# A change to a kernel

A Trainium2 kernel in Tile for eight cores. Each change is traced through the code before it is run; then its result is given, and at the end why.

## The inputs

From the reference program:

~~~python
D_MODEL = 1024
BATCH = 1
SEQ = 256
DEPTH = 1
HEAD_DIM = 64
N_HEADS_NA = 8
N_HEADS_DIL = 8
D_NA = N_HEADS_NA * HEAD_DIM
D_DIL = N_HEADS_DIL * HEAD_DIM
D_MIX = D_NA + D_DIL
GRID_W = 64
NA_ROWS_MAX = 8
NA_COLS = 16
DIL_CONFIGS = ((128, 1), (512, 4), (2048, 16))
Q_BLOCK = 128
PEER_HEADS = 8
PEER_NKEYS = 128
PEER_N = PEER_NKEYS * PEER_NKEYS
PEER_DKEY = 256
PEER_TOPK = 16
PEER_TOKEN_BLOCK = 128
EPS = 1e-6
kernel_name = "hybrid_na_dilated_peer_block"
_drawn_inputs = setup_float32
def setup_float32(seed: int = 0) -> dict:
    key = jax.random.key(0)
    ks = jax.random.split(key, 16)
    f32 = jnp.float32
    L, D = DEPTH, D_MODEL
    def nrm(k, shape, std):
        return jax.random.normal(k, shape, f32) * std
    return {
        "x": nrm(ks[0], (BATCH, SEQ, D), 1.0),
        "c": nrm(ks[1], (BATCH, D), 1.0),
        "ada_w": nrm(ks[2], (L, D, 6 * D), 0.5 * D ** -0.5),
        "ada_b": nrm(ks[3], (L, 6 * D), 0.01),
        "norm1_g": 1.0 + nrm(ks[4], (L, D), 0.02),
        "w_in": nrm(ks[5], (L, D, 3 * D_MIX), D ** -0.5),
        "na_rpb": nrm(ks[6], (L, N_HEADS_NA, 2 * NA_ROWS_MAX - 1, 2 * NA_COLS - 1), 0.1),
        "out_norm_na_g": 1.0 + nrm(ks[7], (L, D_NA), 0.02),
        "out_norm_dil_g": 1.0 + nrm(ks[8], (L, D_DIL), 0.02),
        "w_out": nrm(ks[9], (L, D_MIX, D), D_MIX ** -0.5),
        "norm2_g": 1.0 + nrm(ks[10], (L, D), 0.02),
        "peer_wq": nrm(ks[11], (L, D, PEER_HEADS * PEER_DKEY), D ** -0.5),
        "peer_subkeys": nrm(ks[12], (L, 2, PEER_NKEYS, PEER_DKEY // 2), (PEER_DKEY // 2) ** -0.5),
        "peer_u": nrm(ks[13], (L, PEER_N, D), D ** -0.5),
        "peer_v": nrm(ks[14], (L, PEER_N, D), 1.0),
        "final_g": 1.0 + nrm(ks[15], (D,), 0.02),
    }
def setup_float32(seed=0):
    import zlib
    import numpy as np
    out = dict(_drawn_inputs(seed))
    spreads = {}
    factors = {'norm1_g': 4.169,
     'na_rpb': 2.865,
     'out_norm_na_g': 69.623,
     'out_norm_dil_g': 71.765,
     'final_g': 23.04,
     'norm2_g': 17.964}
    for name, (base, spread) in spreads.items():
        noise = np.random.default_rng([zlib.crc32(name.encode()), seed]).standard_normal(out[name].shape)
        drawn = base * np.exp(spread * noise) if base else spread * noise
        out[name] = __import__('jax').numpy.asarray(drawn.astype(out[name].dtype))
    for name, factor in factors.items():
        out[name] = (out[name] * factor).astype(out[name].dtype)
    return out
def setup_inputs():
    return {k: jnp.asarray(v).astype(jnp.bfloat16) for k, v in setup_float32(0).items()}
~~~

## The kernel

This version passes the check below. Parts that the changes do not touch are left out, as marked.

~~~python
from contextlib import ExitStack
import numpy as np
import ml_dtypes
import concourse.bass as bass
import concourse.tile as tile
from concourse import mybir
F32 = mybir.dt.float32
F16 = mybir.dt.float16
BF16 = mybir.dt.bfloat16
I32 = mybir.dt.int32
U16 = mybir.dt.uint16
AF = mybir.ActivationFunctionType
OP = mybir.AluOpType
AX = mybir.AxisListType
GROUPS = [list(range(8))]
NEG = -1.0e30
EPS = 1e-6
DIL_SCALE = 64.0
def input_shard_spec():
    eight = ("core_a", "core_b", "hbm")
    return {
        "c": (None, eight),
        "ada_w": (None, eight, None),
        "na_rpb": (None, eight, None, None),
        "peer_wq": (None, None, eight),
        "out_norm_na_g": (None, eight),
        "out_norm_dil_g": (None, eight),
    }
def _bias_table():
# ... lines 30 to 32 left out
    mult = (dist <= 64) * 1.0 + (dist % 4 == 0) + (dist % 16 == 0)
# ... lines 34 to 40 left out
    ok = (kc[None, :] >= c0[:, None]) & (kc[None, :] < c0[:, None] + 16)
    na = np.broadcast_to(np.where(ok, 0.0, NEG).astype(bf).view(np.uint16), (8, 128, 64))
    me = np.broadcast_to(np.eye(8).astype(bf).view(np.uint16)[:, None, :], (8, 128, 8))
    return np.ascontiguousarray(np.concatenate([dil, na, me], axis=2)).reshape(1024, 584)
def kernel(tc, ins, outs):
    nc = tc.nc
# ... lines 47 to 50 left out
    ET = mybir.EngineType
    def after(inst, dep, why="bulk load behind an exchange"):
        tc.add_manual_dep(inst.ins, dep.ins.name,
                          mybir.DependencyInfo(mybir.DependencyClass.Sync, mybir.DependencyReason.DATA), reason=why)
        return inst
    with ExitStack() as st:
        cst = st.enter_context(tc.sbuf_pool(name="cst", bufs=1))
        big = st.enter_context(tc.sbuf_pool(name="big", bufs=1))
        wk = st.enter_context(tc.sbuf_pool(name="wk", bufs=1))
        rot = st.enter_context(tc.sbuf_pool(name="rot", bufs=2))
        upl = st.enter_context(tc.sbuf_pool(name="upl", bufs=5))
        pst = st.enter_context(tc.psum_pool(name="pst", bufs=2))
        psm = st.enter_context(tc.psum_pool(name="psm", bufs=2))
        psg = st.enter_context(tc.psum_pool(name="psg", bufs=2))
        st.enter_context(tc.manual_schedule(engines={ET.PE, ET.Activation, ET.DVE, ET.SP}))
        def exchange(dst, src, **pat):
            with tc.collective(replica_groups=GROUPS, shared_outs=[dst], sems=1) as cc:
                (recv,) = cc.sems
                inc = cc.remote_dma_broadcast_einops(dst, src, remote_sem=recv, **pat)
                cc.wait_inc(recv, inc, acquire=[dst])
        def exchanges(items):
            with tc.collective(replica_groups=GROUPS, shared_outs=[i[0] for i in items], sems=len(items)) as cc:
                incs = [cc.remote_dma_broadcast_einops(d, x, remote_sem=sem, **pat)
                        for (d, x, pat), sem in zip(items, cc.sems)]
                for (d, x, pat), sem, inc in zip(items, cc.sems, incs):
                    cc.wait_inc(sem, inc, acquire=[d])
        s.preload_act_table_set("natural_log_exp_and_others")
        ct = cst.tile([128, 1], BF16, name="ct")
        sy.dma_start(out=ct[:], in_=ins["c"].rearrange("o p -> p o"))
        adaw = big.tile([128, 6144], BF16, name="adaw", tag="adaw")
        adsrc = ins["ada_w"][0]
        sy.dma_start(out=adaw[:, 0:2048], in_=adsrc[:, 0:2048])
        xa = big.tile([128, 2, 1024], BF16, name="xa", tag="r1")
        for b in range(2):
            sy.dma_start(out=xa[:, b, :], in_=ins["x"][0][128 * b:128 * b + 128, :])
        vrow = cst.tile([56, 128], BF16, name="vrow")
        sy.dma_start(out=vrow[0:48, :], in_=ins["ada_b"].rearrange("o (k p) -> (o k) p", p=128))
        sy.dma_start(out=vrow[48:56, :], in_=ins["norm1_g"].rearrange("o (k p) -> (o k) p", p=128))
        win = big.tile([128, 8, 6, 64], BF16, name="win", tag="r3")
        wsrc = ins["w_in"].rearrange("o (k p) (c n) -> p (o k) c n", p=128, n=512)
        def load_win(a):
            return [sy.dma_start(out=win[:, :, 2 * a + b, :], in_=wsrc[:, :, 3 * b + a, bass.ds(pid * 64, 64)])
                    for b in range(2)]
        win_q = load_win(0)
        xc = cst.tile([128, 2, 128], BF16, name="xc")
        dif = cst.tile([128, 128], I32, name="dif")
        g.iota(dif[:], pattern=[[1, 128]], base=0, channel_multiplier=-1)
        sumi = cst.tile([128, 128], I32, name="sumi")
        g.iota(sumi[:], pattern=[[1, 128]], base=0, channel_multiplier=1)
        zero = cst.tile([128, 256], BF16, name="zero")
        v.memset(zero[:], 0.0)
        def warm(n, pool=psg, tag="g"):
            wp = pool.tile([128, 256], F32, name="wp", tag=tag)
            for _ in range(n):
                pe.matmul(wp[:], lhsT=zero[:, 0:128], rhs=zero[:], start=True, stop=True)
        warm(6)
        identb = cst.tile([128, 128], BF16, name="identb")
        v.tensor_scalar(out=identb[:], in0=dif[:], scalar1=0, scalar2=None, op0=OP.is_equal)
        ident16 = cst.tile([128, 128], F16, name="ident16")
        v.tensor_copy(out=ident16[:], in_=identb[:])
        ones = cst.tile([128, 128], BF16, name="ones")
        v.memset(ones[:], 1.0 / 1024)
        epst = cst.tile([128, 1], F32, name="epst")
        v.memset(epst[:], EPS)
        ident64 = cst.tile([128, 128], F16, name="ident64")
        v.tensor_scalar(out=ident64[:], in0=ident16[:], scalar1=DIL_SCALE, scalar2=None, op0=OP.mult)
        vrowB = cst.tile([16, 128], BF16, name="vrowB")
        g.dma_start(out=vrowB[0:8, :], in_=ins["norm2_g"].rearrange("o (k p) -> (o k) p", p=128))
        g.dma_start(out=vrowB[8:16, :], in_=ins["final_g"].rearrange("(k p) -> k p", p=128))
        og = cst.tile([128, 1], BF16, name="og")
        g.dma_start(out=og[0:64, :], in_=ins["out_norm_na_g"].rearrange("o p -> p o"))
        g.dma_start(out=og[64:128, :], in_=ins["out_norm_dil_g"].rearrange("o p -> p o"))
        par = cst.tile([16, 128], I32, name="par")
        g.iota(par[:], pattern=[[0, 128]], base=0, channel_multiplier=1)
        iota7 = cst.tile([128, 128], I32, name="iota7")
        g.iota(iota7[:], pattern=[[1, 128]], base=0, channel_multiplier=0)
        code = cst.tile([128, 78], I32, name="code")
# ... lines 128 to 130 left out
        iotaA = cst.tile([128, 16, 16], F16, name="iotaA")
        g.iota(iotaA[:], pattern=[[1, 16], [0, 16]], base=0, channel_multiplier=0,
               allow_small_or_imprecise_dtypes=True)
        sg = cst.tile([128, 1], F32, name="sg")
        v.tensor_scalar(out=sg[:], in0=ct[:], scalar1=-1.0, scalar2=80.0, op0=OP.mult, op1=OP.min)
        s.activation(out=sg[:], in_=sg[:], func=AF.Exp)
        v.tensor_scalar(out=sg[:], in0=sg[:], scalar1=1.0, scalar2=None, op0=OP.add)
        v.reciprocal(out=sg[:], in_=sg[:])
        sc16 = cst.tile([128, 1], F16, name="sc16")
        v.tensor_tensor(out=sc16[:], in0=sg[:], in1=ct[:], op=OP.mult)
        def rpow(dst, ss):
            t = rot.tile(list(ss.shape), F32, name="lnt")
            s.activation(out=t[:], in_=ss, func=AF.Ln, bias=epst[0:ss.shape[0], :])
            s.activation(out=dst, in_=t[:], func=AF.Exp, scale=-0.5)
        def over_t(ap, n=8):
            return ap.unsqueeze(2).broadcast_to([128, n, 32])
        def over_k(ap, n=8):
            return ap.unsqueeze(1).broadcast_to([128, n, 32])
        warm(6, pst, "t")
        ssx = cst.tile([128, 2, 2], F32, name="ssx")
        ss1 = cst.tile([128, 2], F32, name="ss1")
        r0 = cst.tile([128, 2], F32, name="r0")
        diag = wk.tile([128, 2, 128], F16, name="diag")
        def modulate(lo, n, act=False):
            ps = psm.tile([128, n], F32, name="mps", tag="m")
            for f in range(n):
                fc = 128 * (lo + f)
                pe.matmul(ps[:, f:f + 1], lhsT=adaw[:, fc:fc + 128], rhs=sc16[:], start=True, stop=True)
            mine = wk.tile([128, n], F32, name="mymod%d" % lo)
            got = s.activation(out=mine[:], in_=ps[:], func=AF.Copy) if act else v.tensor_copy(out=mine[:], in_=ps[:])
            parts = wk.tile([128, 8, n], F32, name="mod8_%d" % lo)
            return got, parts, (parts[:], mine[:], dict(repeat="R p f -> S p R f"))
        def mod_sum(dst, parts, lo, n):
            v.tensor_reduce(out=dst, in_=parts[:].rearrange("p r f -> p f r"), axis=AX.X, op=OP.add)
            return v.tensor_tensor(out=dst, in0=dst, in1=vec[:, lo:lo + n], op=OP.add)
        got_my, parts1, m_exchange = modulate(0, 16)
        exchanges([m_exchange])
        junk = big.tile([128, 2, 1024], BF16, name="junk", tag="wout")
        for b in range(2):
            s.activation(out=junk[:, b, 0:512], in_=xa[:, b, 0:512], func=AF.Square, accum_out=ssx[:, b, 0:1])
            v.scalar_tensor_tensor(out=junk[:, b, 512:1024], in0=xa[:, b, 512:1024], scalar=1.0, in1=xa[:, b, 512:1024],
                                   op0=OP.mult, op1=OP.mult, accum_out=ssx[:, b, 1:2])
        vec = cst.tile([128, 72], F32, name="vec")
        vps = pst.tile([128, 56], BF16, name="vps", tag="t")
        warm(6, psm, "m")
        pe.transpose(vps[:], vrow[:], identb[0:56, 0:56])
        warm(5, psm, "m")
        v.tensor_tensor(out=ss1[:], in0=ssx[:, :, 0], in1=ssx[:, :, 1], op=OP.add)
        s.activation(out=ss1[:], in_=ss1[:], func=AF.Ln, bias=epst[:], scale=1.0 / 1024)
        s.activation(out=r0[:], in_=ss1[:], func=AF.Exp, scale=-0.5)
        modA = cst.tile([128, 16], F32, name="modA")
        v.tensor_copy(out=vec[:, 0:56], in_=vps[:])
        for b in range(2):
            v.tensor_scalar(out=diag[:, b, :], in0=identb[:], scalar1=r0[:, b:b + 1], scalar2=None, op0=OP.mult)
        mod_sum(modA[:], parts1, 0, 16)
        A1 = cst.tile([128, 8], F32, name="A1")
        v.scalar_tensor_tensor(out=A1[:], in0=modA[:, 8:16], scalar=1.0, in1=vec[:, 48:56], op0=OP.add, op1=OP.mult)
        xTp = [(psm if j % 2 == 0 else psg).tile([128, 2, 256], F32, name="xTp%d" % j, tag="s" if j % 2 == 0 else "g")
               for j in range(4)]
        CK = (0, 2, 1, 3, 4, 6, 5, 7)
        for k in CK:
            for b in range(2):
                pe.matmul(xTp[k // 2][:, k % 2, 128 * b:128 * b + 128], lhsT=xa[:, b, 128 * k:128 * k + 128],
                          rhs=diag[:, b, :], start=True, stop=True)
        rpb = cst.tile([128, 6, 64], BF16, name="rpb")
        rh = ins["na_rpb"].rearrange("a b c d -> (a b c d)")
# ... lines 197 to 201 left out
        bias = big.tile([128, 584], U16, name="bias", tag="bias")
# ... lines 203 to 205 left out
        namask = bias[:, 512:576].bitcast(BF16)
        myhot = bias[:, 576:584].bitcast(BF16)
        sy.dma_start(out=adaw[:, 2048:5120], in_=adsrc[:, 2048:5120])
        sy.dma_start(out=xc[:], in_=ins["x"][0][:, bass.ds(pid * 128, 128)].rearrange("(b p) d -> p b d", p=128))
        wcol = cst.tile([128, 8, 128], BF16, name="wcol")
        wo = ins["w_out"].rearrange("o (h k p) n -> h p (o k) n", h=2, p=64)
        for h in range(2):
            sy.dma_start(out=wcol[64 * h:64 * h + 64, :, :], in_=wo[h][:, :, bass.ds(pid * 128, 128)])
        hT = big.tile([128, 8, 256], F16, name="hT", tag="r2")
        for k in CK:
            i = xTp[k // 2][:, k % 2, :]
            if (k // 2) % 2 == 0:
                hT_inst = v.tensor_scalar(out=hT[:, k, :], in0=i, scalar1=A1[:, k:k + 1], scalar2=modA[:, k:k + 1],
                                          op0=OP.mult, op1=OP.add)
            else:
                s.activation(out=hT[:, k, :], in_=i, func=AF.Identity, scale=A1[:, k:k + 1], bias=modA[:, k:k + 1])
        v.tensor_scalar(out=sumi[:], in0=sumi[:], scalar1=127, scalar2=None, op0=OP.bitwise_and)
        flip = cst.tile([128, 128], BF16, name="flip")
        v.tensor_scalar(out=flip[:], in0=sumi[:], scalar1=63, scalar2=None, op0=OP.is_equal)
        blk = cst.tile([128, 2], BF16, name="blk")
        v.memset(blk[:, 0:2], 0.0)
        v.memset(blk[0:64, 0:1], 1.0 / 512)
        v.memset(blk[64:128, 1:2], 1.0 / 512)
        iotaT = cst.tile([128, 128, 16], F16, name="iotaT")
        iota_inst = g.iota(iotaT[:], pattern=[[1, 128], [0, 16]], base=0, channel_multiplier=0,
               allow_small_or_imprecise_dtypes=True)
        tc.add_manual_dep(iota_inst.ins, hT_inst.ins.name,
                          mybir.DependencyInfo(mybir.DependencyClass.NoSync, mybir.DependencyReason.DATA),
                          reason="not ahead of the exchanges")
        sps = [[(psm if h == 0 else psg).tile([128, 256], F32, name="sp%d%d" % (h, b), tag="s" if h == 0 else "g")
                for b in range(2)] for h in range(2)]
        pps = [psm.tile([128, 256], F32, name="pp%d" % j, tag="m") for j in range(2)]
        qk = [wk.tile([128, 256], F16, name="qk%d" % j) for j in range(2)]
        vv = wk.tile([128, 2, 128], F16, name="vv")
        oT = wk.tile([128, 256], F16, name="oT")
        def project(j):
            for k in CK:
                pe.matmul(pps[j][:], lhsT=win[:, k, 2 * j:2 * j + 2, :].rearrange("p a b -> p (a b)"), rhs=hT[:, k, :],
                          start=(k == CK[0]), stop=(k == CK[7]))
            if j == 0:
                s.activation(out=qk[0][:], in_=pps[0][:], func=AF.Copy, scale=0.125)
            else:
                v.tensor_copy(out=qk[1][:], in_=pps[1][:])
        v_evac = [pst.tile([128, 128], F32, name="ppv", tag="t") for _ in range(2)]
        def project_v(b):
            for k in range(8):
                pe.matmul(v_evac[b][:], lhsT=hT[:, k, 128 * b:128 * b + 128],
                          rhs=win[:, k, 4:6, :].rearrange("p a b -> p (a b)"), start=(k == 0), stop=(k == 7))
        rpbm = cst.tile([128, 6, 64], BF16, name="rpbm")
        v.tensor_tensor(out=rpbm[:], in0=rpb[:], in1=namask.unsqueeze(1).broadcast_to([128, 6, 64]), op=OP.add)
        project(0)
        project(1)
        for b in range(2):
            pe.matmul(sps[1][b][:], lhsT=ident64[:], rhs=dilb[:, b, :], start=True, stop=False)
        for b in range(2):
            pe.matmul(sps[0][b][:], lhsT=flip[:], rhs=rpbm[:, 2 - 2 * b:6 - 2 * b, :].rearrange("p a b -> p (a b)"),
                      start=True, stop=False)
        for h in (1, 0):
            for b in range(2):
                pe.matmul(sps[h][b][:], lhsT=qk[0][64 * h:64 * h + 64, 128 * b:128 * b + 128],
                          rhs=qk[1][64 * h:64 * h + 64, :], start=False, stop=True)
        for b in range(2):
            project_v(b)
        ps_, sms = {}, {}
        for h in (1, 0):
            for b in range(2):
                mx = wk.tile([128, 1], F32, name="mx%d%d" % (h, b))
                v.tensor_reduce(out=mx[:], in_=sps[h][b][:], axis=AX.X, op=OP.max, negate=True)
                p = wk.tile([128, 256], F16, name="p%d%d" % (h, b))
                sm = wk.tile([128, 1], F32, name="sm%d%d" % (h, b))
                s.activation(out=p[:], in_=sps[h][b][:], func=AF.Exp, bias=mx[:], accum_out=sm[:])
                ps_[h, b], sms[h, b] = p, sm
        ptps = {}
        def recip(h, b):
            v.reciprocal(out=sms[h, b][:], in_=sms[h, b][:])
        def scale_p(h, b):
            p = ps_[h, b]
            v.tensor_scalar(out=p[:], in0=p[:], scalar1=sms[h, b][:], scalar2=None, op0=OP.mult)
        recip(1, 0)
        recip(1, 1)
# ... lines 286 to 293 left out
        for h in (1, 0):
            ptps[h] = pst.tile([128, 2, 256], F16, name="ptp", tag="t")
# ... lines 296 to 298 left out
        pTs = [wk.tile([128, 2, 256], F16, name="pT%d" % h) for h in range(2)]
        s.activation(out=pTs[1][:], in_=ptps[1][:], func=AF.Copy)
        v.tensor_copy(out=pTs[0][:], in_=ptps[0][:])
        ops = psm.tile([128, 256], F32, name="ops", tag="s")
        _, parts2, m2_exchange = modulate(16, 24, True)
        vpsB = psm.tile([128, 16], BF16, name="vpsB", tag="m")
        pe.transpose(vpsB[:], vrowB[:], identb[0:16, 0:16])
        for h in (1, 0):
            for kb in range(2):
                pe.matmul(ops[64 * h:64 * h + 64, :], lhsT=vv[:, kb, 64 * h:64 * h + 64], rhs=pTs[h][:, kb, :],
                          start=(kb == 0), stop=(kb == 1))
        warm(3)
        ogf = cst.tile([128, 1], F32, name="ogf")
        v.tensor_copy(out=ogf[:], in_=og[:])
        v.tensor_scalar(out=oT[:], in0=ops[:], scalar1=ogf[:], scalar2=None, op0=OP.mult)
        sqo = wk.tile([128, 256], BF16, name="sqo")
        s.activation(out=sqo[:], in_=ops[:], func=AF.Square)
        ssp = psm.tile([2, 256], F32, name="ssp", tag="m")
        pe.matmul(ssp[:], lhsT=blk[:], rhs=sqo[:], start=True, stop=True)
        ssb = wk.tile([2, 256], BF16, name="ssb")
        v.tensor_copy(out=ssb[:], in_=ssp[:])
        oall = big.tile([128, 8, 256], F16, name="oall", tag="r0")
        ss16 = wk.tile([16, 256], BF16, name="ss16")
        exchanges([m2_exchange, (oall[:], oT[:], dict(repeat="R p f -> S p R f")),
                   (ss16[:], ssb[:], dict(repeat="R p f -> S (R p) f"))])
        wq = big.tile([128, 8, 256], BF16, name="wq", tag="wq")
        sy.dma_start(out=wq[:], in_=ins["peer_wq"].rearrange("o (k p) n -> p (o k) n", p=128))
        subk = cst.tile([128, 2, 128], BF16, name="subk")
        sy.dma_start(out=subk[:], in_=ins["peer_subkeys"].rearrange("o q n d -> n (o q) d"))
        Uq = [upl.tile([128, 4, 1024], BF16, name="uq") for _ in range(4)]
        us = ins["peer_u"].rearrange("o (a b) d -> a (o b) d", a=128)
        vs = ins["peer_v"].rearrange("o (a b) d -> a (o b) d", a=128)
        bulk = []
        def load_rows(dst, src, il, dep=None):
            d = sy.dma_start(out=dst[:, il % 4, :], in_=src[:, bass.ds(pid * 16 + il, 1), :])
            if dep is not None:
                after(d, dep)
            if len(bulk) >= 3:
                after(d, bulk[-3], "paced bulk load")
            bulk.append(d)
        for il in range(4):
            load_rows(Uq[il // 4], us, il)
        v.tensor_copy(out=vec[:, 56:72], in_=vpsB[:])
        xcp = pst.tile([128, 2, 128], BF16, name="xcp", tag="t")
        for b in range(2):
            pe.transpose(xcp[:, b, :], xc[:, b, :], identb[:])
        xcT = wk.tile([128, 256], BF16, name="xcT")
        v.tensor_copy(out=xcT[:], in_=xcp[:].rearrange("p b t -> p (b t)"))
        sel = cst.tile([16, 2, 128], BF16, name="sel")
        v.tensor_scalar(out=par[:], in0=par[:], scalar1=1, scalar2=None, op0=OP.bitwise_and)
        for h in range(2):
            v.tensor_scalar(out=sel[:, h, :], in0=par[:], scalar1=h, scalar2=None, op0=OP.is_equal)
        one8 = cst.tile([8, 128], BF16, name="one8")
        got_o = v.memset(one8[:], 1.0)
        for il in range(4, 9):
            load_rows(Uq[il // 4], us, il, got_o if il == 4 else None)
        modB = cst.tile([128, 24], F32, name="modB")
        mod_sum(modB[:], parts2, 16, 24)
        G1, SH2, SC2 = modB[:, 0:8], modB[:, 8:16], modB[:, 16:24]
        mine2 = wk.tile([128, 2, 8], F32, name="mine2")
        A2 = mine2[:, 1, :]
        v.scalar_tensor_tensor(out=A2, in0=SC2, scalar=1.0, in1=vec[:, 56:64], op0=OP.add, op1=OP.mult)
        v.tensor_copy(out=mine2[:, 0, :], in_=G1)
        v.tensor_tensor(out=mine2[:], in0=mine2[:], in1=myhot.unsqueeze(1).broadcast_to([128, 2, 8]), op=OP.mult)
        own2 = cst.tile([128, 2], F32, name="own2")
        v.tensor_reduce(out=own2[:], in_=mine2[:], axis=AX.X, op=OP.add)
        h2n = wk.tile([128, 8, 264], F16, name="h2n")
        v.tensor_copy(out=h2n[:, :, 256], in_=SH2)
        UT = big.tile([128, 16, 8, 128], BF16, name="UT")
        gl = big.tile([128, 16, 256], F16, name="gl")
        done_t = [0]
        Vq = []
        def load_v(i):
            t = upl.tile([128, 4, 1024], BF16, name="uq")
            for il in range(4 * i, 4 * i + 4):
                load_rows(t, vs, il)
            Vq.append(t)
        wide = [True]
        uts = []
        def u_transposes_pe(il):
            done_t[0] = il + 1
            for hf in range(2):
                pool, tag = (psg, "g") if wide[0] and il % 2 else (pst, "t")
                ut = pool.tile([128, 4, 128], BF16, name="ut", tag=tag)
                for c in range(4):
                    cc_ = 4 * hf + c
                    pe.transpose(ut[:, c, :], Uq[il // 4][:, il % 4, 128 * cc_:128 * cc_ + 128], identb[:])
                uts.append((il, hf, ut))
        def u_evac(ev):
            for e in ev:
                il, hf, ut = uts.pop(0)
                if e == "v":
                    v.tensor_copy(out=UT[:, il, 4 * hf:4 * hf + 4, :], in_=ut[:])
                else:
                    s.activation(out=UT[:, il, 4 * hf:4 * hf + 4, :], in_=ut[:], func=AF.Copy)
                if hf and il % 4 == 3 and il // 4 < 3:
                    late_v.append(il // 4 + 1)
        def u_transposes(ev, upto):
            while done_t[0] < upto:
                u_transposes_pe(done_t[0])
                u_evac(ev)
        late_v = []
        u_transposes("ss", 1)
        warm(2, psm, "s")
        yps = [psm.tile([128, 256], F32, name="yps%d" % h, tag="s") for h in range(2)]
        rps = [psm.tile([128, 256], F32, name="rps%d" % h, tag="m") for h in range(2)]
        for h in range(2):
            pe.matmul(rps[h][:], lhsT=sel[:, h, :], rhs=ss16[:], start=True, stop=True)
        for k in range(8):
            for h in range(2):
                sl = slice(64 * h, 64 * h + 64)
                pe.matmul(yps[h][:], lhsT=wcol[sl, k, :], rhs=oall[sl, k, :], start=(k == 0), stop=(k == 7))
        r1 = wk.tile([128, 2, 256], F32, name="r1", tag="w2a")
        for h in range(2):
            rpow(r1[:, h, :], rps[h][:])
        x2 = wk.tile([128, 256], F32, name="x2")
        for h in range(2):
            v.scalar_tensor_tensor(out=r1[:, h, :], in0=yps[h][:], scalar=own2[:, 0:1], in1=r1[:, h, :],
                                   op0=OP.mult, op1=OP.mult)
            v.tensor_tensor(out=x2[:], in0=r1[:, h, :], in1=xcT[:] if h == 0 else x2[:], op=OP.add)
        h2o = wk.tile([128, 256], F16, name="h2o")
        sq2 = wk.tile([128, 256], BF16, name="sq2")
        v.tensor_tensor(out=sq2[:], in0=x2[:], in1=x2[:], op=OP.mult)
        u_transposes("ss", 3)
        s.activation(out=h2o[:], in_=x2[:], func=AF.Copy, scale=own2[:, 1:2])
        u_transposes_pe(3)
        ss2p = psm.tile([1, 256], F32, name="ss2p", tag="m")
        pe.matmul(ss2p[:], lhsT=ones[:, 0:1], rhs=sq2[:], start=True, stop=True)
        ss2b = wk.tile([1, 256], BF16, name="ss2b")
        got_h = v.tensor_copy(out=ss2b[:], in_=ss2p[:])
        h2T = big.tile([128, 8, 256], F16, name="h2T", tag="r1")
        u_evac("sv")
        ss8 = wk.tile([8, 256], BF16, name="ss8")
        xnew = wk.tile([128, 8, 32], F32, name="xnew")
        exchanges([(h2T[:], h2o[:], dict(repeat="R p f -> S p R f")),
                   (ss8[:], ss2b[:], dict(repeat="R p f -> S (R p) f")),
                   (xnew[:], x2[:], dict(rearrange="R p (S t) -> S p R t"))])
        for il in range(9, 16):
            load_rows(Uq[il // 4], us, il, got_h if il == 9 else None)
        sy.dma_start(out=adaw[:, 5120:6144], in_=adsrc[:, 5120:6144])
        def a_block(il):
            ap_ = psm.tile([128, 257], F32, name="ap", tag="m")
            for c in range(8):
                pe.matmul(ap_[:], lhsT=UT[:, il, c, :], rhs=h2n[:, c, 0:257], start=(c == 0), stop=(c == 7))
            ub = rot.tile([128, 1], F32, name="ub")
            s.activation(out=ub[:], in_=ap_[:, 256:257], func=AF.Copy)
            s.activation(out=gl[:, il, :], in_=ap_[:, 0:256], func=AF.Gelu, bias=ub[:])
        load_v(0)
        skT = cst.tile([128, 2, 128], BF16, name="skT")
        skp = pst.tile([128, 2, 128], BF16, name="skp", tag="t")
        for q in range(2):
            pe.transpose(skp[:, q, :], subk[:, q, :], identb[:])
        v.tensor_copy(out=skT[:], in_=skp[:])
        qbp = psg.tile([128, 2], F32, name="qbp", tag="g")
        for q in range(2):
            for c in range(8):
                pe.matmul(qbp[:, q:q + 1], lhsT=wq[:, c, 128 * q:128 * q + 128], rhs=h2n[:, c, 256:257],
                          start=(c == 0), stop=(c == 7))
        qb = cst.tile([128, 2], F32, name="qb")
        v.tensor_copy(out=qb[:], in_=qbp[:])
        u_transposes("sv", 6)
        r2 = wk.tile([128, 256], F16, name="r2")
        r2p = psm.tile([128, 256], F32, name="r2p", tag="m")
        pe.matmul(r2p[:], lhsT=one8[:], rhs=ss8[:], start=True, stop=True)
        rpow(r2[:], r2p[:])
        s.preload_act_table_set("gelu_and_others")
        qT = wk.tile([128, 2, 256], F16, name="qT")
        qf = wk.tile([128, 2, 256], F32, name="qf", tag="w2b")
        for q in range(2):
            pp = psm.tile([128, 256], F32, name="pq", tag="s")
            for c in range(8):
                pe.matmul(pp[:], lhsT=wq[:, c, 128 * q:128 * q + 128], rhs=h2T[:, c, :], start=(c == 0), stop=(c == 7))
            o = qT[:, q, :].rearrange("p (h r t) -> p r h t", h=2, r=8)
            v.tensor_tensor(out=qf[:, q, :], in0=pp[:], in1=r2[:], op=OP.mult)
            v.tensor_scalar(out=o, in0=qf[:, q, :].rearrange("p (r h t) -> p r h t", h=2, t=16), scalar1=qb[:, q:q + 1],
                            scalar2=None, op0=OP.add)
        g.tensor_tensor(out=h2n[:, 5:8, 0:256], in0=h2T[:, 5:8, :], in1=r2[:].unsqueeze(1).broadcast_to([128, 3, 256]),
                        op=OP.mult)
        v.tensor_tensor(out=h2n[:, 0:5, 0:256], in0=h2T[:, 0:5, :], in1=r2[:].unsqueeze(1).broadcast_to([128, 5, 256]),
                        op=OP.mult)
        u_transposes("ss", 8)
        wide[0] = False
        scp = psm.tile([128, 2, 2, 128], F32, name="scp", tag="s")
        for q in range(2):
            for b in range(2):
                pe.matmul(scp[:, q, b, :], lhsT=qT[:, q, 128 * b:128 * b + 128], rhs=skT[:, q, :], start=True, stop=True)
        ge = wk.tile([128, 2, 16], F32, name="ge")
        def route():
            scs = wk.tile([128, 4, 128], I32, name="scs", tag="w2c")
            v.scalar_tensor_tensor(out=scs[:], in0=scp[:].rearrange("p q b n -> p (q b) n").bitcast(I32), scalar=-128,
                                   in1=iota7[:].unsqueeze(1).broadcast_to([128, 4, 128]),
                                   op0=OP.bitwise_and, op1=OP.bitwise_or)
            top = wk.tile([128, 2, 2, 16], F32, name="top")
            topf = top[:].rearrange("p q b a -> p (q b) a")
            x0 = scs[:].bitcast(F32)
            x1 = wk.tile([128, 4, 128], F32, name="x1", tag="w2a")
# ... lines 495 to 500 left out
            tix = wk.tile([128, 4, 16], I32, name="tix")
            v.tensor_scalar(out=tix[:], in0=topf.bitcast(I32), scalar1=127, scalar2=None, op0=OP.bitwise_and)
            tixb = wk.tile([128, 4, 16, 16], F16, name="tixb", tag="w2d")
            g.tensor_copy(out=tixb[:], in_=tix[:].unsqueeze(3).broadcast_to([128, 4, 16, 16]))
            cand = wk.tile([128, 2, 78], F32, name="cand")
            for (o, a0, na, nb) in ((0, 0, 2, 16), (32, 2, 2, 5), (42, 4, 12, 3)):
                v.tensor_tensor(out=cand[:, :, o:o + na * nb].rearrange("p b (x y) -> p b x y", y=nb),
                                in0=top[:, 0, :, a0:a0 + na].unsqueeze(3).broadcast_to([128, 2, na, nb]),
                                in1=top[:, 1, :, 0:nb].unsqueeze(2).broadcast_to([128, 2, na, nb]), op=OP.add)
            ci = cand[:].bitcast(I32)
            v.scalar_tensor_tensor(out=ci, in0=ci, scalar=-256, in1=code[:].unsqueeze(1).broadcast_to([128, 2, 78]),
                                   op0=OP.bitwise_and, op1=OP.bitwise_or)
            best = wk.tile([128, 2, 16], F32, name="best")
            c1 = wk.tile([128, 2, 78], F32, name="c1")
# ... lines 515 to 518 left out
            for b in range(2):
                v.max(out=best[:, b, 8:16], in_=c1[:, b])
            v.tensor_tensor(out=ge[:], in0=best[:], in1=best[:, :, 0:1].broadcast_to([128, 2, 16]), op=OP.subtract)
            pa = wk.tile([128, 2, 2, 16], I32, name="pa")
            bi = best[:].bitcast(I32)
            v.tensor_scalar(out=pa[:, 0], in0=bi, scalar1=4, scalar2=15, op0=OP.logical_shift_right,
                            op1=OP.bitwise_and)
            v.tensor_scalar(out=pa[:, 1], in0=bi, scalar1=15, scalar2=None, op0=OP.bitwise_and)
            paf = wk.tile([128, 4, 16], F16, name="paf")
            v.tensor_copy(out=paf[:], in_=pa[:].rearrange("p q b j -> p (q b) j"))
            gd = wk.tile([128, 2, 16], F32, name="gd")
            return paf, gd, tixb
        def route2(paf, gd, tixb):
            v.tensor_scalar(out=gd[:], in0=ge[:], scalar1=-1.0, scalar2=1.0, op0=OP.mult, op1=OP.add)
            eq = wk.tile([128, 4, 16, 16], F16, name="eq", tag="w2b")
# ... lines 534 to 539 left out
            gz = wk.tile([128, 2], F32, name="gz")
# ... lines 541 to 544 left out
            pk = wk.tile([128, 2, 3, 16], F16, name="pk")
# ... lines 546 to 550 left out
        def send_route(pk):
            pkp = pst.tile([48, 256], F16, name="pkp", tag="t")
            for b in range(2):
                pe.transpose(pkp[:, 128 * b:128 * b + 128], pk[:, b].rearrange("p a b -> p (a b)"), ident16[:])
            pks = wk.tile([48, 8, 2, 16], F16, name="pks")
            v.tensor_copy(out=pks[:], in_=pkp[:].rearrange("p (b s t) -> p s b t", b=2, s=8))
            rt = wk.tile([128, 3, 32], F16, name="rt")
            exchange(rt[:], pks[:].rearrange("p s b t -> p (s b t)"),
                     rearrange="R (k j) (S t) -> S (R j) k t", sizes=dict(k=3))
            return rt
        ohs = big.tile([128, 2, 2, 128, 16], F16, name="ohs", tag="wout")
        eh = wk.tile([128, 8, 32], F16, name="eh")
        el = wk.tile([128, 16, 32], F16, name="el")
        def one_hots(b, rt):
            v.tensor_tensor(out=ohs[:, b, 0], in0=rt[:, 0, 16 * b:16 * b + 16].unsqueeze(1).broadcast_to([128, 128, 16]),
                            in1=iotaT[:], op=OP.is_equal)
            if b == 0:
                loi = wk.tile([128, 32], I32, name="loi")
                v.tensor_copy(out=loi[:], in_=rt[:, 1, :])
                v.tensor_scalar(out=loi[:], in0=loi[:], scalar1=15, scalar2=None, op0=OP.bitwise_and)
                lo = wk.tile([128, 32], F16, name="lo")
                v.tensor_copy(out=lo[:], in_=loi[:])
                hi = wk.tile([128, 32], F16, name="hi")
# ... lines 574 to 585 left out
        gss = [big.tile([128, 128, 16], F16, name="gs%d" % b, tag="r%d" % b) for b in range(2)]
        def gate_matrix(b, tqs, ev):
            gs = gss[b]
            for tq in tqs:
                gp = psg.tile([128, 4, 128], F32, name="gp", tag="g")
# ... lines 591 to 600 left out
            gr = big.tile([128, 8, 16, 16], F16, name="gr%d" % b, tag="r%d" % (2 + b))
# ... lines 602 to 604 left out
        W = big.tile([128, 16, 256], F16, name="W")
        Wv = W[:].rearrange("p i (r h t) -> p i r h t", h=2, t=16)
        glv = gl[:].rearrange("p i (r h t) -> p i r h t", h=2, t=16)
        def weigh(iq, b, gr):
            sl = slice(4 * iq, 4 * iq + 4)
            v.tensor_tensor(out=Wv[:, sl, :, b, :], in0=gr[:, :, sl, :].rearrange("p r i t -> p i r t"),
                            in1=glv[:, sl, :, b, :], op=OP.mult)
        def flush_v():
            while late_v:
                load_v(late_v.pop(0))
        flush_v()
        parts_r = route()
        for il in range(4):
# ... lines 618 to 638 left out
        _, parts3, m3_exchange = modulate(40, 8, True)
# ... lines 640 to 650 left out
        G2 = cst.tile([128, 8], F32, name="G2")
# ... lines 652 to 659 left out
        class Half:
            def __init__(self, hf, pool, tag):
                self.hf = hf
                self.sqs = {}
                self.xf = wk.tile([128, 8, 16], F32, name="xf%d" % hf)
                self.xg = wk.tile([128, 8, 16], BF16, name="xg%d" % hf)
                self.cs = psg.tile([16, 1], F32, name="cs4_%d" % hf, tag="g")
                self.fp = [pool.tile([16, 512], BF16, name="fp%d%d" % (hf, j), tag=tag) for j in range(2)]
            def multiply(self, c0, c1):
                n = c1 - c0
                ypart = wk.tile([128, 8, n, 16], BF16, name="ypart%d_%d" % (self.hf, c0))
                for c in range(c0, c1):
                    yp = psm.tile([128, 128], F32, name="yp", tag="m")
# ... lines 673 to 681 left out
                yall = wk.tile([128, 8, 16 * n], BF16, name="yall%d_%d" % (self.hf, c0))
                exchange(yall[:], ypart[:].rearrange("p s c t -> p (s c t)"), rearrange="R p (S f) -> S p R f")
                return yall
            def finish(self, c0, c1, yall):
                n, sl, xf = c1 - c0, slice(c0, c1), self.xf
                ysum = psm.tile([128, 16 * n], F32, name="ysum", tag="m")
                for r in range(8):
                    pe.matmul(ysum[:], lhsT=identb[:], rhs=yall[:, r, :], start=(r == 0), stop=(r == 7))
                v.tensor_tensor(out=xf[:, sl], in0=ysum[:].rearrange("p (c t) -> p c t", t=16),
                                in1=xnv[:, self.hf, sl], op=OP.add)
                sq = wk.tile([128, n, 16], BF16, name="sqf%d_%d" % (self.hf, c0))
                s.activation(out=sq[:], in_=xf[:, sl], func=AF.Square)
                self.sqs[c0] = sq
                gf = vec[:, 64 + c0:64 + c1].unsqueeze(2).broadcast_to([128, n, 16])
                v.tensor_tensor(out=self.xg[:, sl], in0=xf[:, sl], in1=gf, op=OP.mult)
            def finish_pe(self, c0, c1):
                sq = self.sqs[c0]
                for c in range(c0, c1):
                    pe.matmul(self.cs[:], lhsT=sq[:, c - c0, :], rhs=ones[:, 0:1], start=(c == 0), stop=(c == 7))
                for c in range(c0, c1):
                    pe.transpose(self.fp[c // 4][:, 128 * (c % 4):128 * (c % 4) + 128], self.xg[:, c, :], identb[:])
            def store(self):
                r3 = wk.tile([16, 1], F32, name="r3_%d" % self.hf)
                rpow(r3[:], self.cs[:])
                fo = wk.tile([16, 1024], BF16, name="fo%d" % self.hf, tag=("w2c", "w2d")[self.hf])
                v.tensor_scalar(out=fo[:, 0:512], in0=self.fp[0][:], scalar1=r3[:], scalar2=None, op0=OP.mult)
                s.activation(out=fo[:, 512:1024], in_=self.fp[1][:], func=AF.Copy, scale=r3[:])
                fall = big.tile([16, 8, 1024], BF16, name="fall%d" % self.hf, tag=("adaw", "wout")[self.hf])
                exchange(fall[:], fo[:], repeat="R p f -> S p R f")
                sy.dma_start(out=out[0].rearrange("(r h p) d -> h p r d", r=8, h=2)[self.hf], in_=fall[:])
# ... lines 712 to 733 left out
~~~

## The check

Each version is built for the chip and then run in the instruction-level simulator with its race detector on. The run must end, and the outputs must be finite and agree with the reference within bounds. A version can fail by a data race, a semaphore race, a deadlock, NaN or inf, wrong values, a read of memory that it has not written, or a refusal by the build. The simulator fills memory that was never written with NaN and refuses most reads of bytes that still belong to an earlier tile. Tile gives a tile its slot at its first write; tiles of one tag take their slots in the order in which the code first writes them, while other ready work may be reordered; a deadlock over slots is found when the kernel is built. The race detector takes semaphore waits and drains, with what follows from them, as order. Queue order serves between TensorE's matmuls and transposes, except in the row-tile case below; on another engine it does not order a compute instruction's write after an earlier compute instruction's read, whatever the distance. It also counts as data races, when nothing orders them, two engines on one PSUM bank and 32-partition quadrant, reads included; two matmuls from different row tiles of one tiling mode into one bank and quadrant; and two Pool instructions in which different Q7 cores both read or both write the same 16 partitions, the cores being counted from each operand's start partition. A wait on an engine's compute instruction covers its earlier compute instructions. Most reads of SBUF or PSUM bytes last written under another tensor's name are refused, padding included.

## Change 1, to the kernel above

~~~diff
--- before.py
+++ after.py
@@ -160,6 +160,12 @@
             got = s.activation(out=mine[:], in_=ps[:], func=AF.Copy) if act else v.tensor_copy(out=mine[:], in_=ps[:])
             parts = wk.tile([128, 8, n], F32, name="mod8_%d" % lo)
             return got, parts, (parts[:], mine[:], dict(repeat="R p f -> S p R f"))
+        def modulate_pe(lo, n):
+            ps = psm.tile([128, n], F32, name="mps", tag="m")
+            for f in range(n):
+                fc = 128 * (lo + f)
+                pe.matmul(ps[:, f:f + 1], lhsT=adaw[:, fc:fc + 128], rhs=sc16[:], start=True, stop=True)
+            return ps
         def mod_sum(dst, parts, lo, n):
             v.tensor_reduce(out=dst, in_=parts[:].rearrange("p r f -> p f r"), axis=AX.X, op=OP.add)
             return v.tensor_tensor(out=dst, in0=dst, in1=vec[:, lo:lo + n], op=OP.add)
@@ -180,11 +186,11 @@
         s.activation(out=r0[:], in_=ss1[:], func=AF.Exp, scale=-0.5)
         modA = cst.tile([128, 16], F32, name="modA")
         v.tensor_copy(out=vec[:, 0:56], in_=vps[:])
-        for b in range(2):
-            v.tensor_scalar(out=diag[:, b, :], in0=identb[:], scalar1=r0[:, b:b + 1], scalar2=None, op0=OP.mult)
         mod_sum(modA[:], parts1, 0, 16)
         A1 = cst.tile([128, 8], F32, name="A1")
         v.scalar_tensor_tensor(out=A1[:], in0=modA[:, 8:16], scalar=1.0, in1=vec[:, 48:56], op0=OP.add, op1=OP.mult)
+        for b in range(2):
+            v.tensor_scalar(out=diag[:, b, :], in0=identb[:], scalar1=r0[:, b:b + 1], scalar2=None, op0=OP.mult)
         xTp = [(psm if j % 2 == 0 else psg).tile([128, 2, 256], F32, name="xTp%d" % j, tag="s" if j % 2 == 0 else "g")
                for j in range(4)]
         CK = (0, 2, 1, 3, 4, 6, 5, 7)
@@ -266,6 +272,7 @@
                           rhs=qk[1][64 * h:64 * h + 64, :], start=False, stop=True)
         for b in range(2):
             project_v(b)
+        mod2 = modulate_pe(16, 24)
         ps_, sms = {}, {}
         for h in (1, 0):
             for b in range(2):
@@ -275,6 +282,10 @@
                 sm = wk.tile([128, 1], F32, name="sm%d%d" % (h, b))
                 s.activation(out=p[:], in_=sps[h][b][:], func=AF.Exp, bias=mx[:], accum_out=sm[:])
                 ps_[h, b], sms[h, b] = p, sm
+        mine_b = wk.tile([128, 24], F32, name="mymod16")
+        s.activation(out=mine_b[:], in_=mod2[:], func=AF.Copy)
+        parts2 = wk.tile([128, 8, 24], F32, name="mod8_16")
+        exchanges([(parts2[:], mine_b[:], dict(repeat="R p f -> S p R f"))])
         ptps = {}
         def recip(h, b):
             v.reciprocal(out=sms[h, b][:], in_=sms[h, b][:])
@@ -299,15 +310,16 @@
         pTs = [wk.tile([128, 2, 256], F16, name="pT%d" % h) for h in range(2)]
         s.activation(out=pTs[1][:], in_=ptps[1][:], func=AF.Copy)
         v.tensor_copy(out=pTs[0][:], in_=ptps[0][:])
-        ops = psm.tile([128, 256], F32, name="ops", tag="s")
-        _, parts2, m2_exchange = modulate(16, 24, True)
         vpsB = psm.tile([128, 16], BF16, name="vpsB", tag="m")
         pe.transpose(vpsB[:], vrowB[:], identb[0:16, 0:16])
+        xcp = psm.tile([128, 2, 128], BF16, name="xcp", tag="m")
+        for b in range(2):
+            pe.transpose(xcp[:, b, :], xc[:, b, :], identb[:])
+        ops = psm.tile([128, 256], F32, name="ops", tag="s")
         for h in (1, 0):
             for kb in range(2):
                 pe.matmul(ops[64 * h:64 * h + 64, :], lhsT=vv[:, kb, 64 * h:64 * h + 64], rhs=pTs[h][:, kb, :],
                           start=(kb == 0), stop=(kb == 1))
-        warm(3)
         ogf = cst.tile([128, 1], F32, name="ogf")
         v.tensor_copy(out=ogf[:], in_=og[:])
         v.tensor_scalar(out=oT[:], in0=ops[:], scalar1=ogf[:], scalar2=None, op0=OP.mult)
@@ -316,10 +328,31 @@
         ssp = psm.tile([2, 256], F32, name="ssp", tag="m")
         pe.matmul(ssp[:], lhsT=blk[:], rhs=sqo[:], start=True, stop=True)
         ssb = wk.tile([2, 256], BF16, name="ssb")
-        v.tensor_copy(out=ssb[:], in_=ssp[:])
+        got_o = v.tensor_copy(out=ssb[:], in_=ssp[:])
+        v.tensor_copy(out=vec[:, 56:72], in_=vpsB[:])
+        xcT = wk.tile([128, 256], BF16, name="xcT")
+        v.tensor_copy(out=xcT[:], in_=xcp[:].rearrange("p b t -> p (b t)"))
+        sel = cst.tile([16, 2, 128], BF16, name="sel")
+        v.tensor_scalar(out=par[:], in0=par[:], scalar1=1, scalar2=None, op0=OP.bitwise_and)
+        for h in range(2):
+            v.tensor_scalar(out=sel[:, h, :], in0=par[:], scalar1=h, scalar2=None, op0=OP.is_equal)
+        one8 = cst.tile([8, 128], BF16, name="one8")
+        v.memset(one8[:], 1.0)
+        modB = cst.tile([128, 24], F32, name="modB")
+        mod_sum(modB[:], parts2, 16, 24)
+        G1, SH2, SC2 = modB[:, 0:8], modB[:, 8:16], modB[:, 16:24]
+        mine2 = wk.tile([128, 2, 8], F32, name="mine2")
+        A2 = mine2[:, 1, :]
+        v.scalar_tensor_tensor(out=A2, in0=SC2, scalar=1.0, in1=vec[:, 56:64], op0=OP.add, op1=OP.mult)
+        v.tensor_copy(out=mine2[:, 0, :], in_=G1)
+        v.tensor_tensor(out=mine2[:], in0=mine2[:], in1=myhot.unsqueeze(1).broadcast_to([128, 2, 8]), op=OP.mult)
+        own2 = cst.tile([128, 2], F32, name="own2")
+        v.tensor_reduce(out=own2[:], in_=mine2[:], axis=AX.X, op=OP.add)
+        h2n = wk.tile([128, 8, 264], F16, name="h2n")
+        v.tensor_copy(out=h2n[:, :, 256], in_=SH2)
         oall = big.tile([128, 8, 256], F16, name="oall", tag="r0")
         ss16 = wk.tile([16, 256], BF16, name="ss16")
-        exchanges([m2_exchange, (oall[:], oT[:], dict(repeat="R p f -> S p R f")),
+        exchanges([(oall[:], oT[:], dict(repeat="R p f -> S p R f")),
                    (ss16[:], ssb[:], dict(repeat="R p f -> S (R p) f"))])
         wq = big.tile([128, 8, 256], BF16, name="wq", tag="wq")
         sy.dma_start(out=wq[:], in_=ins["peer_wq"].rearrange("o (k p) n -> p (o k) n", p=128))
@@ -336,34 +369,8 @@
             if len(bulk) >= 3:
                 after(d, bulk[-3], "paced bulk load")
             bulk.append(d)
-        for il in range(4):
-            load_rows(Uq[il // 4], us, il)
-        v.tensor_copy(out=vec[:, 56:72], in_=vpsB[:])
-        xcp = pst.tile([128, 2, 128], BF16, name="xcp", tag="t")
-        for b in range(2):
-            pe.transpose(xcp[:, b, :], xc[:, b, :], identb[:])
-        xcT = wk.tile([128, 256], BF16, name="xcT")
-        v.tensor_copy(out=xcT[:], in_=xcp[:].rearrange("p b t -> p (b t)"))
-        sel = cst.tile([16, 2, 128], BF16, name="sel")
-        v.tensor_scalar(out=par[:], in0=par[:], scalar1=1, scalar2=None, op0=OP.bitwise_and)
-        for h in range(2):
-            v.tensor_scalar(out=sel[:, h, :], in0=par[:], scalar1=h, scalar2=None, op0=OP.is_equal)
-        one8 = cst.tile([8, 128], BF16, name="one8")
-        got_o = v.memset(one8[:], 1.0)
-        for il in range(4, 9):
-            load_rows(Uq[il // 4], us, il, got_o if il == 4 else None)
-        modB = cst.tile([128, 24], F32, name="modB")
-        mod_sum(modB[:], parts2, 16, 24)
-        G1, SH2, SC2 = modB[:, 0:8], modB[:, 8:16], modB[:, 16:24]
-        mine2 = wk.tile([128, 2, 8], F32, name="mine2")
-        A2 = mine2[:, 1, :]
-        v.scalar_tensor_tensor(out=A2, in0=SC2, scalar=1.0, in1=vec[:, 56:64], op0=OP.add, op1=OP.mult)
-        v.tensor_copy(out=mine2[:, 0, :], in_=G1)
-        v.tensor_tensor(out=mine2[:], in0=mine2[:], in1=myhot.unsqueeze(1).broadcast_to([128, 2, 8]), op=OP.mult)
-        own2 = cst.tile([128, 2], F32, name="own2")
-        v.tensor_reduce(out=own2[:], in_=mine2[:], axis=AX.X, op=OP.add)
-        h2n = wk.tile([128, 8, 264], F16, name="h2n")
-        v.tensor_copy(out=h2n[:, :, 256], in_=SH2)
+        for il in range(9):
+            load_rows(Uq[il // 4], us, il, got_o if il == 2 else None)
         UT = big.tile([128, 16, 8, 128], BF16, name="UT")
         gl = big.tile([128, 16, 256], F16, name="gl")
         done_t = [0]
@@ -399,7 +406,8 @@
                 u_evac(ev)
         late_v = []
         u_transposes("ss", 1)
-        warm(2, psm, "s")
+        u_transposes_pe(1)
+        warm(3, psm, "s")
         yps = [psm.tile([128, 256], F32, name="yps%d" % h, tag="s") for h in range(2)]
         rps = [psm.tile([128, 256], F32, name="rps%d" % h, tag="m") for h in range(2)]
         for h in range(2):
@@ -419,8 +427,10 @@
         h2o = wk.tile([128, 256], F16, name="h2o")
         sq2 = wk.tile([128, 256], BF16, name="sq2")
         v.tensor_tensor(out=sq2[:], in0=x2[:], in1=x2[:], op=OP.mult)
-        u_transposes("ss", 3)
+        u_evac("ss")
+        u_transposes_pe(2)
         s.activation(out=h2o[:], in_=x2[:], func=AF.Copy, scale=own2[:, 1:2])
+        u_evac("ss")
         u_transposes_pe(3)
         ss2p = psm.tile([1, 256], F32, name="ss2p", tag="m")
         pe.matmul(ss2p[:], lhsT=ones[:, 0:1], rhs=sq2[:], start=True, stop=True)
~~~

### Trace

1. The hunks in order.
 - `modulate_pe`: new helper; one psm tile on tag "m", shape [128, n] F32, from `adaw` and `sc16`.
 - `diag`: its two DVE writes move below `mod_sum` and `A1`.
 - `mod2 = modulate_pe(16, 24)` after `project_v`: tag "m", 24 PE matmuls.
 - `mine_b`, `parts2` and a one-item exchange after the Exp loop.
 - `modulate(16, 24, True)` goes; `vpsB` stays on "m"; `xcp` moves from pst "t" to psm "m"; `ops` (tag "s") comes after them; `warm(3)` goes.
 - `got_o` becomes the `ssb` copy. The `vpsB` and `xcp` copies, `sel`, `one8`, `modB`, `own2` and column 256 of `h2n` move behind it, ahead of the `oall` exchange.
 - That exchange loses one item.
 - The U loads become one loop of nine, the dependency at il == 2.
 - U transposes and evacuations for il 1 and 2 are re-spaced; the warm count on "s" goes from 2 to 3.

2. `diag` move. The writers use `identb` and `r0`; the readers are the `xTp` matmuls, still written later. `mod_sum` and `A1` read `vec[:, 0:16]` and `vec[:, 48:56]`, filled by the copy from `vps`, which stays ahead. This closes on `v.tensor_copy(out=vec[:, 0:56], in_=vps[:])`.

3. `mod2` inputs. Chunks 16 to 39 read `adaw` columns 2048 to 5119, exactly what `sy.dma_start(out=adaw[:, 2048:5120], ...)` writes earlier. The output is 24 fp32, 96 bytes, inside one bank. Each column is a single matmul with start=True, so bits cleared by a later column harm no open sum.

4. `mod2` slot. psm has bufs=2, so tag "m" has two slots, A and B. `pps[0]` and `pps[1]` hold them during projection. `mod2` needs one, freed by `s.activation(out=qk[0][:], in_=pps[0][:], ...)`, issued well before. `mod2` takes A. Nothing blocks here.

5. `mine_b` is a ScalarE copy out of `mod2`, legal for PSUM, on one bank that no other engine uses then. The exchange sends `mine_b` to `parts2`, whose first reader is `mod_sum(modB[:], parts2, 16, 24)`, later. No read precedes its writer.

6. Tag "m" after that. Writes in PE order:
 - `vpsB`: `pe.transpose(vpsB[:], vrowB[:], ...)` takes B, freed by `v.tensor_copy(out=qk[1][:], in_=pps[1][:])`.
 - `xcp`: its transposes take A, freed by the `mine_b` activation.
 - `ssp`: `pe.matmul(ssp[:], lhsT=blk[:], rhs=sqo[:], ...)` needs a third slot.
 Question: which of A and B is free when `ssp` is first written?

7. Readers of the two holders. `vpsB` has one reader, `v.tensor_copy(out=vec[:, 56:72], in_=vpsB[:])`. `xcp` has one reader, `v.tensor_copy(out=xcT[:], in_=xcp[:]...)`. Both are DVE instructions, and both are now written after `got_o = v.tensor_copy(out=ssb[:], in_=ssp[:])`. A slot frees only after all accessors of its tile are done, so neither slot frees before one of those copies runs.

8. DVE order. The kernel enters `tc.manual_schedule(engines={ET.PE, ET.Activation, ET.DVE, ET.SP})`, so DVE and PE keep the written order. The DVE queue near here reads: `ogf`, `oT`, `ssb` from `ssp`, `vec[:, 56:72]` from `vpsB`, `xcT` from `xcp`. The `ssb` copy reads what the `ssp` matmul writes. The chain is:
 - the `ssp` matmul waits for the release of `vpsB` (or of `xcp`);
 - that release waits for the `vec` copy (or the `xcT` copy);
 - that copy stands behind the `ssb` copy on DVE;
 - the `ssb` copy waits for the `ssp` matmul.
 The cycle closes.

9. Could the earlier code have met the same cycle? There the "m" tiles were `mps` (16, 24), `vpsB`, `ssp`. `ssp` took the slot of `mps`, freed by a ScalarE activation issued before it, while `vpsB` stayed live in the other. Two live tiles fitted two slots, and `xcp` lived on pst "t". Moving `xcp` to "m" makes three tiles live at once. The shape differs in exactly the place that matters.

10. Could another "m" slot exist? pst "t" 2, psm "s" 2, psm "m" 2 and psg "g" 2 make 8 banks, all of PSUM. The tag keeps two. Could hidden lines free one? The parts left out between `recip(1, 1)` and `pTs` come before the first write of `vpsB` and so cannot read it or `xcp`. No unseen line lies between `vpsB` and the `ssb` copy.

11. The remaining hunks. `ops` on "s" replaces the `sps[0][...]` tiles, whose Exp reads are done. The U row loop: `bulk` paces loads three back, `got_o` now names the `ssb` copy at il == 2. That copy precedes the loads, with no dependency back on them. `uts` counts: `u_transposes("ss", 1)` leaves it empty and `done_t` 1; `u_transposes_pe(1)` adds two on "g"; the first `u_evac("ss")` empties it; il 2 adds two on "t" and the second `u_evac("ss")` pops them; il 3 adds two, popped by "sv". At most two are pending, and the pops match.

12. Other moved reads. `own2` depends on `parts2` and `myhot`, both written before. `h2n[:, :, 256]` is written before `a_block` and `qbp`. The PE transposes of `xcp` are BF16 runs of 128 elements starting on 4-byte boundaries; legal. `vpsB` keeps its one bank. None of these fails before the cycle.

13. Weighing. The one fault found is the slot cycle on psm "m". It holds whichever of the two slots the allocator would pick, since both holders are read by DVE instructions behind the `ssb` copy. It uses no timing, only the fixed orders of PE and DVE. A cycle over slots is found when the kernel is built, so it would come before any simulated race or value. The one way out would be for DVE's written order not to bind under the manual schedule. The forecast is a deadlock, reported at build time.

Verdict before the run: it deadlocks (chance of passing: 4 in 100).

### Result

The version deadlocked.

~~~text
concourse.bass_interp.DeadlockException: Deadlock detected!
Tile ssp_455 (needed by I-456, InstMatmult from kernel.py::329) is waiting for a slot of tag 'm' of pool 'psm' (bufs=2); all of that tag's slots are held by vpsB_440, xcp_442.
If the tiles on a line above must be live at the same time, raise bufs= for their tag or give some of them another tag.
Core 0, ins I-458, InstTensorCopy from kernel.py::331 deadlocked waiting for instruction I-456, InstMatmult from kernel.py::329 to complete in instruction I-458
Core 0, ins I-459, InstTensorCopy from kernel.py::332 deadlocked waiting for instruction I-458, InstTensorCopy from kernel.py::331 to start in instruction I-459
Core 0, ins I-461, InstTensorCopy from kernel.py::334 deadlocked waiting for instruction I-459, InstTensorCopy from kernel.py::332 to start in instruction I-461
Core 0, ins I-463, InstTensorScalarPtr from kernel.py::336 deadlocked waiting for instruction I-461, InstTensorCopy from kernel.py::334 to start in instruction I-463
Core 0, ins I-464, InstTensorScalarPtr from kernel.py::338 deadlocked waiting for instruction I-463, InstTensorScalarPtr from kernel.py::336 to complete in instruction I-464
Core 0, ins I-465, InstTensorScalarPtr from kernel.py::338 deadlocked waiting for instruction I-463, InstTensorScalarPtr from kernel.py::336 to complete in instruction I-465
Core 0, ins I-465, InstTensorScalarPtr from kernel.py::338 deadlocked waiting for instruction I-464, InstTensorScalarPtr from kernel.py::338 to start in instruction I-465
Core 0, ins I-467, InstMemset from kernel.py::340 deadlocked waiting for instruction I-465, InstTensorScalarPtr from kernel.py::338 to start in instruction I-467
Core 0, ins I-469, InstTensorReduce from kernel.py::170 deadlocked waiting for instruction I-467, InstMemset from kernel.py::340 to start in instruction I-469
Core 0, ins I-470, InstTensorTensor from kernel.py::171 deadl
~~~

## Trying a fix

Step 8 found this fault: `ssp_455`, first written by I-456, waits for `vpsB_440` or `xcp_442` on tag 'm' of 'psm' (bufs=2), while I-459, the `vec` copy, stands behind I-458, the `ssb` copy. A repair must put one holder's only reader ahead of I-458.

~~~diff
--- before.py
+++ after.py
@@ -329,6 +329,6 @@
         pe.matmul(ssp[:], lhsT=blk[:], rhs=sqo[:], start=True, stop=True)
         ssb = wk.tile([2, 256], BF16, name="ssb")
+        v.tensor_copy(out=vec[:, 56:72], in_=vpsB[:])
         got_o = v.tensor_copy(out=ssb[:], in_=ssp[:])
-        v.tensor_copy(out=vec[:, 56:72], in_=vpsB[:])
         xcT = wk.tile([128, 256], BF16, name="xcT")
         v.tensor_copy(out=xcT[:], in_=xcp[:].rearrange("p b t -> p (b t)"))
~~~

The `vec` copy needs only the `vpsB` transpose, already queued on PE, so it releases a slot for `ssp` while `xcp` keeps the other. Both are free again before `rps` needs two. The banks stay at 8, and `uts` holds at most two entries. The remaining risk is a fault that the build stop hid: the earlier `parts2` exchange is not ordered against the `oall` exchange by data. That risk looks moderate. Chance of passing: 80 in 100.

The patched version passed the check.

The pass confirms that one holder's reader ahead of the `ssb` copy breaks the wait; it says nothing of which other hunks are sound alone, and the patched version was not run on a chip. The patch cures the fault for the check and keeps the change. The `ssb` copy, and the send to `ss16` that reads it, now stand after the `vec` copy on DVE. By the same rule, moving the `xcT` copy ahead instead would also free a slot, though that was not run. The "must" before the patch is too strict: as the message says, another tag for one of the tiles, such as the tag 't' of `pst` that `xcp` had before, would also take it out of the wait.

## Why change 1 failed

The deciding rule is that a tile keeps its slot until its readers have run, and that later work on an engine listed in `manual_schedule` may not overtake earlier work. It comes from the code and the message. Before the change, the slot for `ssp` came from `mps`, whose reader was a ScalarE copy written ahead of it, so the late read of `vpsB` on DVE did no harm.

On a chip. The build stops while the instructions are being ordered, so no program exists and nothing reaches a chip.

The trace in hindsight. Steps 6 to 8 decided it, and they hold.

The recounts hold: chunks 16 to 39 cover columns 2048 to 5119, 24 fp32 make 96 bytes, and four tags of two bufs make 8 banks. Step 9's comparison is also right.

Step 13 left open whether DVE's written order binds. The message settles that. Step 10 touched left-out lines but used only their position before the first write of `vpsB`. The patched version swaps two DVE lines and passes, so the stop at build time hid no second fault that the check reports.

To carry over. When a pool tile moves to another tag, or its last use moves later on an engine with fixed order, list the tag's live tiles at each first write. Where they fill its slots, check that the remaining uses of some holder can all run without waiting, directly or through an engine's written order, for the new tile.
